# A two-layer trunk of feed-forward, attention, gated linear attention and convolution

A Trainium2 kernel in raw Bass, and a series of changes to it. Each change is traced through the code, then its result is given.

Each pass of the `Fori` over `DEPTH` layers streams 93 weight units through three slots: SP loads `raw`, the scalar engine copies it to `whi`, and the vector engine subtracts to make `wlo`. The tensor engine then forms each product from three matmuls, hi by hi, hi by lo and lo by hi. Counted semaphores order the ring: `raw_ready`, `hi_ready` and `lo_ready` rise as a unit moves forward, `w_used` frees `whi` and `wlo`, and `lo_ready` frees `raw` for the next load. Between its feed-forward blocks a layer runs differential attention, chunked gated linear attention whose chunk states are kept in `ST`, and a convolution shared between the vector and tensor engines. The end of a layer already splits units 93 and 94, the next layer's first two, while its last gated update of `X` is under way.

## The inputs

The reference program's inputs, by name, type and shape:

~~~text
x: float32 [1, 256, 1024]
p: float32 [2, 1, 256, 256]
ffn1_norm: float32 [2, 1024]
ffn1_w_gate: float32 [2, 1024, 2816]
ffn1_w_up: float32 [2, 1024, 2816]
ffn1_w_down: float32 [2, 2816, 1024]
mix_norm: float32 [2, 1024]
w_in: float32 [2, 1024, 2848]
w_out: float32 [2, 1024, 1024]
gla_gk_up_f: float32 [2, 16, 128]
gla_gk_bias_f: float32 [2, 128]
gla_gk_up_b: float32 [2, 16, 128]
gla_gk_bias_b: float32 [2, 128]
gla_out_norm: float32 [2, 64]
diff_q_norm: float32 [2, 64]
diff_k_norm: float32 [2, 64]
diff_lambda: float32 [2, 4, 64]
diff_out_norm: float32 [2, 128]
rel_bias: float32 [32, 4, 2]
conv_dw_w: float32 [2, 31, 256]
conv_dw_b: float32 [2, 256]
conv_norm_g: float32 [2, 256]
conv_norm_b: float32 [2, 256]
ffn2_norm: float32 [2, 1024]
ffn2_w_gate: float32 [2, 1024, 2816]
ffn2_w_up: float32 [2, 1024, 2816]
ffn2_w_down: float32 [2, 2816, 1024]
ple_norm: float32 [2, 1024]
ple_w_gate: float32 [2, 1024, 1024]
ple_w_proj: float32 [2, 256, 1024]
~~~

## The kernel

This version passes the check below. Parts that the changes do not touch are left out, as marked.

~~~python
from contextlib import ExitStack
import numpy as np
import concourse.bass as bass
from concourse import mybir
P = 128
DEPTH, SEQ, D = 2, 256, 1024
D_FF, D_IN, PLE_DIM = 2816, 2848, 256
TOKS = SEQ // P
KD = D // P
HEADS, DK, DV, CHUNK = 4, 32, 64, 64
DIFF_DQK, DIFF_DV = 64, 128
CONV_K, CONV_PAD = 31, 15
BUCKETS, MAX_DISTANCE = 32, 128
EPS = 1e-6
C_Q, C_K, C_V, C_O, C_LOW, C_DQ, C_DK, C_DV, C_CA, C_CG = 0, 128, 256, 512, 768, 800, 1312, 1824, 2336, 2592
GROUPS = [(C_CA, 512), (C_DQ, 512), (C_DK, 512), (C_DQ // 2, C_DQ // 2), (C_Q, C_DQ // 2), (C_DV, 512)]
S_CW, S_CB, S_CG, S_CBETA = 0, 62, 64, 66
S_GBF, S_GBB, S_GGLA, S_GQ, S_GK, S_GDIFF, S_ONE_LAM, S_LAM, S_LP, S_UP = 68, 69, 70, 71, 72, 73, 74, 75, 76, 332
S_N = 588
K_ID, K_ONE, K_EPS, K_ONE1, K_N = 0, 128, 256, 257, 258
M_BM, M_RST, M_TRI, M_N = 0, 256, 768, 1280
I_HOT, I_REL, I_N = 0, 512, 520
REL_N = 2 * SEQ - 1
WIN = P + SEQ
RING = 3
CHUNKS = D_FF // 256
DOWN = [3, 3, 3, 3, 3, 3, 4]
U_FFN = (0, 52)
U_IN, U_OUT, U_PP, U_PG = 36, 48, 88, 89
UNITS = 93
F_NORM = (0, 15, 22, 37, 41)
F_HT = (4, 26)
F_Y = 19
FILLS = 41
ACT_STEPS = 2
DVE_STEPS = 37
TAPS_AT = [4, 2, 4, 2, 1, 3, 2, 1, 1, 4]
TAPS_PE = (5, 2)
def trunk(nc, x, pt, gains, small, consts, masks, rel, w_gate, w_up, w_down, w_in, w_out, ple_gate, ple_proj, out,
          steps=None):
    f32, f32r, u32 = mybir.dt.float32, mybir.dt.float32r, mybir.dt.uint32
    ALU, ACT, AX = mybir.AluOpType, mybir.ActivationFunctionType, mybir.AxisListType
    act_steps, dve_steps = steps or (ACT_STEPS, DVE_STEPS)
    counted = {}
    scratch = nc.dram_tensor("rel_scratch", (8, P, 512), f32, kind="Internal")
    at = [16512]
    def place(name, shape, dt=f32, offset=None):
        n = 4 * int(np.prod(shape[1:]))
        n += -n % 32
        if offset is None:
            offset = at[0]
            at[0] += n
        return nc.alloc_sbuf_tensor_at(name, shape, dt, offset=offset)
    raw = [place(f"raw{i}", [P, 2048]) for i in range(RING)]
    whi = [place(f"whi{i}", [P, 2048], f32r) for i in range(RING)]
    wlo = [place(f"wlo{i}", [P, 2048], f32r) for i in range(RING)]
    X = place("X", [P, TOKS, D])
    a0_at = at[0]
    A0 = [place(f"A0{s}", [P, KD, SEQ], f32r) for s in ("hi", "lo")]
    a1_at = at[0]
    A1 = [place(f"A1{s}", [P, KD, SEQ], f32r) for s in ("hi", "lo")]
    ht_at = at[0]
    HT = [place(f"HT{s}", [P, D_FF // P, SEQ], f32r) for s in ("hi", "lo")]
    XS = place("XS", [P, TOKS, 512])
    ACC = XS
    SQ = place("SQ", [P, TOKS, 512])
    h_at = at[0]
    H = place("H", [P, 3, TOKS, 256])
    SG = place("SG", [P, TOKS, 256])
    GB = place("GB", [P, D])
    PT = place("PT", [P, 2, SEQ])
    PTS = [place(f"PT{s}", [P, 2, SEQ], f32r) for s in ("hi", "lo")]
    SM = place("SM", [P, S_N])
    CN = place("CN", [P, K_N])
    CM = place("CM", [P, M_N])
    wb_at = at[0]
    WB = place("WB", [P, 8, WIN])
    U = place("U", [P, 2, SEQ + 2 * CONV_PAD])
    STAT = place("STAT", [P, 128])
    assert at[0] <= 229344, at[0]
    PJ = place("PJ", [P, TOKS, D_IN], offset=ht_at)
    g_at = ht_at + 4 * TOKS * D_IN
    QK = place("QK", [P, 2, SEQ], offset=g_at)
    B = place("B", [P, 2, SEQ], offset=g_at + 2048)
    GA = place("GA", [P, 2, SEQ], offset=g_at + 2 * 2048)
    EP = place("EP", [P, 2, SEQ], offset=g_at + 3 * 2048)
    EN = place("EN", [P, 2, SEQ], offset=g_at + 4 * 2048)
    KET = place("KET", [P, 4, P], offset=g_at + 5 * 2048)
    LOW = place("LOW", [32, SEQ], offset=g_at + 6 * 2048)
    ST = place("ST", [P, 2, 3, 256], offset=g_at + 6 * 2048 + 1024)
    TG = place("TG", [P, 2, 256], offset=g_at + 6 * 2048 + 1024 + 6144)
    assert g_at + 6 * 2048 + 1024 + 6144 + 2048 <= ht_at + 2 * 4 * (D_FF // P) * SEQ
    VR = place("VR", [P, SEQ], offset=g_at + 4 * 2048)[:]
    AS = [place(f"AS{h}", [P, 512], offset=a0_at + 2048 * h) for h in range(4)]
    YC = place("YC", [P, 2, SEQ], offset=a0_at + 8192)
    DIAG = [place("DIAG0", [P, 2 * TAPS_PE[0], P], offset=g_at), place("DIAG1", [P, 2 * TAPS_PE[1], P], offset=a0_at + 10240)]
    assert TAPS_PE[0] <= 6 and TAPS_PE[1] <= 6 and sum(TAPS_AT) + sum(TAPS_PE) == CONV_K
    QT, KT = (place(n, [P, 4, SEQ], offset=a1_at + 8192 * i) for i, n in enumerate(("QT", "KT")))
    WT = [place(f"WT{i}", [P, 512], offset=a1_at + 8192 * i + 4096) for i in (0, 1)]
    V2 = [place(f"V2_{t}", [P, 2, 256], offset=a1_at + 8192 * t + 6144) for t in (0, 1)]
    SP = place("SP", [P, 2, 4, SEQ], offset=h_at)
    ON = place("ON", [BUCKETS, I_N], offset=wb_at)
    RT = place("RT", [8, 512], offset=wb_at + 4096)
    ident = CN[:, K_ID:K_ID + P]
    SS = STAT[:, 0:4]
    MS = STAT[:, 4:6]
    RS = STAT[:, 6:8]
    TT = STAT[:, 8:16]
    DC = STAT[:, 16:24]
    QS = STAT[:, 24:40]
    KS = STAT[:, 40:56]
    MX = STAT[:, 56:60]
    NX = STAT[:, 60:64]
    SUMS = STAT[:, 64:80]
    RC = STAT[:, 80:96]
    CF = STAT[:, 96:98]
    NLAM = STAT[:, 98:99]
    LE = STAT[:, 99:101]
    YS = STAT[:, 104:112]
    ZS = STAT[:, 112:120]
    LD = STAT[:, 120:122]
    bank = [nc.alloc_psum_tensor(f"bank{i}", [P, 512], f32) for i in range(8)]
    with ExitStack() as ctx:
        class Signal:
            def __init__(self, name, per_layer, primed=0):
                self.sem = ctx.enter_context(nc.semaphore(name))
                self.per_layer, self.primed = per_layer, primed
            def at(self, layer, n):
                return layer * self.per_layer + (self.primed + n)
        passed = {e: ctx.enter_context(nc.semaphore(f"passed_{e}")) for e in ("sp", "pool", "dve")}
# ... lines 131 to 134 left out
        x_loaded = ctx.enter_context(nc.semaphore("x_loaded"))
        x_rest_loaded = ctx.enter_context(nc.semaphore("x_rest_loaded"))
        const_loaded = ctx.enter_context(nc.semaphore("const_loaded"))
        once_loaded = ctx.enter_context(nc.semaphore("once_loaded"))
        rel_stored = ctx.enter_context(nc.semaphore("rel_stored"))
        rel_loaded = ctx.enter_context(nc.semaphore("rel_loaded"))
        masks_loaded = ctx.enter_context(nc.semaphore("masks_loaded"))
        rel_psum = ctx.enter_context(nc.semaphore("rel_psum"))
        rt_copied = ctx.enter_context(nc.semaphore("rt_copied"))
        y_stored = ctx.enter_context(nc.semaphore("y_stored"))
# ... lines 145 to 165 left out
        conv_in = Signal("conv_in", 1)
        conv_step = Signal("conv_step", 2 * sum(TAPS_AT) + 1)
        diag_ready = Signal("diag_ready", 2)
        conv_pe = Signal("conv_pe", 1)
# ... lines 170 to 183 left out
        low_ready = Signal("low_ready", 1)
        z_psum = Signal("z_psum", 1)
        z_abs = Signal("z_abs", 1)
        z_min = Signal("z_min", 1)
        z_log = Signal("z_log", 1)
        b_ready = Signal("b_ready", 1)
        e_ready = Signal("e_ready", 1)
        gated_ready = Signal("gated_ready", 1)
        go_tanh = Signal("go_tanh", 2)
        v2_zero = Signal("v2_zero", 1)
        as_zero = Signal("as_zero", 4)
        v2_ready = Signal("v2_ready", 1)
        ket_T = Signal("ket_T", 1)
        ket_ready = Signal("ket_ready", 1)
        gla_sc = Signal("gla_sc", 4)
        gla_a = Signal("gla_a", 4)
        ds_psum = Signal("ds_psum", 4)
        ds_read = Signal("ds_read", 4)
        st_ready = Signal("st_ready", 1)
        gla_o = Signal("gla_o", 2)
        gla_sq = Signal("gla_sq", 2)
# ... lines 205 to 238 left out
        OUT_K = ((0, 1, 6, 7), (2, 3, 4, 5))
        unit_words = {}
        for f in (0, 1):
            for c in range(2 * CHUNKS):
                unit_words[U_FFN[f] + c] = 2048
            for d in range(14):
                unit_words[U_FFN[f] + 22 + d] = 512 * DOWN[d % 7]
        for g, (_, n) in enumerate(GROUPS):
            unit_words[U_IN + 2 * g] = unit_words[U_IN + 2 * g + 1] = 4 * n
        for u in (*range(U_OUT, U_OUT + 4), *range(U_PP, UNITS + 2)):
            unit_words[u] = 2048
        PAIR = [(0, 1), (2, 3), (6, 7)]
        G_PAIR = [PAIR[1], PAIR[0]]
        def xhalf(half):
            return slice(512 * half, 512 * half + 512)
        def n_gu(f, c):
            return f * (CHUNKS + 2 + 8) + c
        N_DOWN = (CHUNKS, 2 * CHUNKS + 10)
        N_IN, N_OUT = CHUNKS + 2, CHUNKS + 8
        N_PG = 2 * CHUNKS + 12
        ENDS = {1: [(N_DOWN[0] + h, U_FFN[0] + 22 + 7 * h + 6) for h in (0, 1)],
# ... lines 260 to 262 left out
        ACC_PAIR = {1: (PAIR[2], PAIR[0]), 2: (PAIR[0], PAIR[1]), 3: (PAIR[2], PAIR[1]), 4: (PAIR[1], PAIR[1])}
        PP_PAIR = (PAIR[0], PAIR[2])
        def product_done(layer, n_first, last_unit, tok):
            if tok == 0:
                return gemm_tok0.sem, gemm_tok0.at(layer, n_first + 1)
            return w_used.sem, w_used.at(layer, last_unit + 1)
        block = ctx.enter_context(nc.Block())
        @block.sync
        def _(sp):
# ... lines 272 to 274 left out
            def load(us, i, pieces):
                sp.wait_ge(lo_ready.sem, lo_ready.at(layer, 6 * i + (us + 1 - RING)))
                sp.sem_inc(passed["sp"], 1)
                for dst, src in pieces:
                    sp.dma_start(dst, src).then_inc(raw_ready[us % RING].sem, 16)
            def slot(us, k, n):
                return raw[us % RING][:, 0:k * n].rearrange("p (k n) -> p k n", k=k)
# ... lines 282 to 334 left out
            sp.wait_ge(y_stored, 64)
        @block.gpsimd
        def _(pool):
            pool.dma_start(ON[:], rel).then_inc(once_loaded, 16)
            pool.dma_start(GB[:], gains[0:1, :].partition_broadcast(P)).then_inc(gain_ready.sem, 16)
            pool.wait_ge(rt_copied, 1)
            pool.wait_ge(hi_ready.sem, 20)
            pool.dma_start(scratch.ap(), RT[:].unsqueeze(1).to_broadcast([8, P, 512])).then_inc(rel_stored, 16)
            pool.wait_ge(rel_stored, 16)
            pool.dma_start(WB[:], bass.AP(scratch, P - 1, [[511, P], [512 * P, 8], [1, WIN]])).then_inc(rel_loaded, 16)
            pool.dma_start(CM[:], masks).then_inc(masks_loaded, 16)
            with pool.Fori(0, DEPTH) as layer:
                pool.wait_ge(x_half.sem, x_half.at(layer, 0))
                pool.dma_start(SM[:], small[layer]).then_inc(small_ready.sem, 16)
                pool.dma_start(PT[:], pt[layer]).then_inc(pt_ready.sem, 16)
                for t in (0, 1):
                    last = nc.gpsimd.memset(V2[t][:], 0.0)
                last.then_inc(v2_zero.sem, 1)
                for q in (1, 2, 3, 4):
                    pool.wait_ge(xs_ready.sem, xs_ready.at(layer, 4 * q))
                    pool.dma_start(GB[:], gains[bass.ds(4 * layer + q, 1), :].partition_broadcast(P)).then_inc(gain_ready.sem, 16)
                    if q == 1:
                        pool.wait_ge(proj_ready.sem, proj_ready.at(layer, 10))
                        pool.wait_ge(v2_zero.sem, v2_zero.at(layer, 1))
                        pool.sem_inc(passed["pool"], 1)
                        for t in (0, 1):
                            for par in (0, 1):
                                r = slice(64 * par, 64 * par + 64)
                                last = nc.gpsimd.tensor_copy(V2[t][r, par, :], PJ[r, t, C_V:C_V + 256])
                        last.then_inc(v2_ready.sem, 1)
                        pool.wait_ge(v2_ready.sem, v2_ready.at(layer, 1))
                        pool.wait_ge(w_used.sem, w_used.at(layer, U_OUT))
                        pool.sem_inc(passed["pool"], 1)
                        for h in range(4):
                            nc.gpsimd.memset(AS[h][:], 0.0).then_inc(as_zero.sem, 1)
        @block.scalar
        def _(act):
            one, eps = CN[:, K_ONE1:K_ONE1 + 1], CN[:, K_EPS:K_EPS + 1]
            act.wait_ge(const_loaded, 16)
            act.wait_ge(rel_psum, 1)
# ... lines 375 to 377 left out
            def link(ins):
                chain[0] += 1
                ins.then_inc(act_step.sem, 1)
                act.wait_ge(act_step.sem, act_step.at(layer, chain[0]))
            def split(u, i=0):
                act.wait_ge(w_used.sem, w_used.at(layer, 6 * i + (u + 1 - RING)))
                act.wait_ge(raw_ready[u % RING].sem, raw_ready[u % RING].at(layer, 64 * i + 32 * (u // RING + 1)))
                n = unit_words[u]
                nc.scalar.activation(whi[u % RING][:, 0:n], raw[u % RING][:, 0:n], ACT.Copy).then_inc(hi_ready.sem, 1)
            def fill_hi(dst, n, b, gain=1.0):
                act.wait_ge(tp_full.sem, tp_full.at(layer, n + 1))
                src = bank[b][:]
                if len(dst.shape) == 3:
                    src = src.rearrange("p (k t) -> p k t", k=dst.shape[1])
                nc.scalar.activation(dst, src, ACT.Copy, scale=gain).then_inc(tp_hi.sem, 1)
            def norm_fill(q, j, A):
                half, tok = j // 2, j % 2
                fill_hi(A[0][:, 4 * half:4 * half + 4, P * tok:P * tok + P], F_NORM[q] + j, 4 + tok)
            def square(q, half, tok):
                act.wait_ge(x_half.sem, x_half.at(layer, 4 * q - 4 + (2 * half + tok + 1) if q else 0))
                if q:
                    act.wait_ge(rstd_ready.sem, rstd_ready.at(layer, q))
# ... lines 400 to 407 left out
            with act.Fori(0, DEPTH) as layer:
# ... lines 409 to 416 left out
                def head_sqrt(q):
                    act.wait_ge(ms_ready.sem, ms_ready.at(layer, q + 1))
                    nc.scalar.activation(MS, MS, ACT.Sqrt).then_inc(sd_ready.sem, 1)
# ... lines 420 to 425 left out
                def ht_fill(f, c, i=0):
                    fill_hi(HT[0][:, bass.ds(6 * i + 2 * c, 2), :], 3 * i + (F_HT[f] + c), 4)
# ... lines 428 to 457 left out
                def evacuate(g):
                    c0, n = GROUPS[g]
                    for tok in (0, 1):
# ... lines 461 to 463 left out
                        nc.scalar.activation(PJ[:, tok, c0:c0 + n], bank[G_PAIR[g % 2][tok]][:, 0:n], ACT.Copy,
                                             scale=RS[:, tok:tok + 1]).then_inc(proj_ready.sem, 1)
                def square_qk(i, c0):
                    for tok in (0, 1):
                        act.wait_ge(proj_ready.sem, proj_ready.at(layer, 2 * (1 + i) + tok + 1))
                        if i:
                            act.wait_ge(dqk_ms.sem, dqk_ms.at(layer, 1))
                        ins = nc.scalar.activation(SQ[:, tok, :], PJ[:, tok, c0:c0 + 512], ACT.Square)
                    ins.then_inc(dqk_sq.sem, 1)
                def sqrt_qk(i):
                    act.wait_ge(dqk_ms.sem, dqk_ms.at(layer, i + 1))
                    S_ = (QS, KS)[i]
                    nc.scalar.activation(S_, S_, ACT.Sqrt).then_inc(dqk_sd.sem, 1)
# ... lines 477 to 503 left out
                for tok in (0, 1):
                    act.wait_ge(proj_ready.sem, proj_ready.at(layer, tok + 1))
                    nc.scalar.activation(PJ[:, tok, C_CG:C_CG + 256], PJ[:, tok, C_CG:C_CG + 256], ACT.Tanh,
                                         scale=0.5).then_inc(cg_tanh.sem, 1)
# ... lines 508 to 526 left out
                for tok in (0, 1):
                    act.wait_ge(proj_ready.sem, proj_ready.at(layer, 6 + tok + 1))
                    nc.scalar.activation(TG[:, tok, :], PJ[:, tok, C_O:C_O + 256], ACT.Tanh,
                                         scale=0.5).then_inc(go_tanh.sem, 1)
# ... lines 531 to 560 left out
                act.wait_ge(ket_T.sem, ket_T.at(layer, 1))
                nc.scalar.activation(KET[:].rearrange("p a b -> p (a b)"), bank[4][:], ACT.Copy).then_inc(ket_ready.sem, 1)
                diagonals(0)
                softmax(2)
# ... lines 565 to 591 left out
                for t in (0, 1):
                    ins = nc.scalar.activation(SQ[:, t, :], PJ[:, t, C_DQ:C_DQ + 512], ACT.Square)
                ins.then_inc(o_sq.sem, 1)
                act.wait_ge(conv_act.sem, conv_act.at(layer, 1))
# ... lines 596 to 606 left out
                split(53)
                ffn(1, A1)
                act.wait_ge(pt_ready.sem, pt_ready.at(layer, 16))
                act.wait_ge(w_used.sem, w_used.at(layer, U_FFN[1] + 22 + 12))
                nc.scalar.activation(PTS[0][:], PT[:], ACT.Copy).then_inc(pt_hi.sem, 1)
                head(3, A1, 90)
                split(91)
                head_sqrt(3)
                for half in (0, 1):
                    if half == 0:
                        split(92)
                    for tok in (0, 1):
                        act.wait_ge(*product_done(layer, N_PG + half, U_PG + 2 * half + 1, tok))
                        if half == 0 and tok == 0:
                            act.wait_ge(rstd_ready.sem, rstd_ready.at(layer, 4))
                        nc.scalar.activation(SQ[:, tok, :], bank[ACC_PAIR[4][half][tok]][:], ACT.Tanh,
                                             scale=RS[:, tok:tok + 1]).then_inc(pg_tanh.sem, 1)
                    if half == 0:
                        act.wait_ge(x_half.sem, x_half.at(layer, 14))
                        split(UNITS)
                        for tok in (0, 1):
                            norm_fill(4, tok, A0)
                        split(UNITS + 1)
                counted["act"] = chain[0]
        @block.vector
        def _(dve):
            nc.vector.memset(U[:], 0.0)
            dve.wait_ge(x_loaded, 16)
# ... lines 635 to 641 left out
            def link(ins):
                chain[0] += 1
                ins.then_inc(dve_step.sem, 1)
                dve.wait_ge(dve_step.sem, dve_step.at(layer, chain[0]))
            def split(u, i=0):
                dve.wait_ge(hi_ready.sem, hi_ready.at(layer, 6 * i + (u + 1)))
                n = unit_words[u]
                nc.vector.tensor_tensor(wlo[u % RING][:, 0:n], raw[u % RING][:, 0:n],
                                        whi[u % RING][:, 0:n].bitcast(f32), ALU.subtract).then_inc(lo_ready.sem, 1)
# ... lines 651 to 660 left out
            def norm_fill(q, j, A):
                half, tok = j // 2, j % 2
                v = [a[:, 4 * half:4 * half + 4, P * tok:P * tok + P] for a in A]
                fill_lo(v[0], v[1], F_NORM[q] + j, 4 + tok)
# ... lines 665 to 670 left out
            def scaled(q, half, tok):
                if half == 0 and tok == 0:
                    dve.wait_ge(gain_ready.sem, gain_ready.at(layer, 16 * q))
                dve.wait_ge(x_half.sem, x_half.at(layer, 4 * q - 4 + 2 * half + tok + 1 if q else 0))
                if half:
                    dve.wait_ge(tp_full.sem, tp_full.at(layer, F_NORM[q] + tok + 1))
                nc.vector.tensor_tensor(XS[:, tok, :], X[:, tok, xhalf(half)], GB[:, xhalf(half)],
                                        ALU.mult).then_inc(xs_ready.sem, 1)
# ... lines 679 to 684 left out
            with dve.Fori(0, DEPTH) as layer:
# ... lines 686 to 701 left out
                def head_rstd(q):
                    dve.wait_ge(sd_ready.sem, sd_ready.at(layer, q + 1))
                    if q < 3:
                        nc.vector.reciprocal(RS, MS).then_inc(rstd_ready.sem, 1)
                    else:
                        link(nc.vector.reciprocal(RS, MS))
                        nc.vector.tensor_scalar(RS, RS, 0.5, None, ALU.mult).then_inc(rstd_ready.sem, 1)
# ... lines 709 to 714 left out
                def ht_fill(f, c, i=0):
                    v = [a[:, bass.ds(6 * i + 2 * c, 2), :] for a in HT]
                    fill_lo(v[0], v[1], 3 * i + (F_HT[f] + c), 4)
# ... lines 718 to 760 left out
                def ms_qk(i):
                    dve.wait_ge(dqk_sq.sem, dqk_sq.at(layer, i + 1))
                    S_ = (QS, KS)[i]
                    link(nc.vector.tensor_reduce(S_, SQ[:].rearrange("p t (g d) -> p (t g) d", d=DIFF_DQK), AX.X, ALU.add))
                    nc.vector.tensor_scalar(S_, S_, 1 / DIFF_DQK, EPS, ALU.mult, ALU.add).then_inc(dqk_ms.sem, 1)
                def norm_qk(i, c0):
                    dve.wait_ge(dqk_sd.sem, dqk_sd.at(layer, i + 1))
                    S_ = (QS, KS)[i]
# ... lines 769 to 788 left out
                def masked(h):
                    dve.wait_ge(gla_sc.sem, gla_sc.at(layer, h + 1))
                    dve.wait_ge(as_zero.sem, as_zero.at(layer, h + 1))
                    dve.sem_inc(passed["dve"], 1)
                    nc.vector.copy_predicated(AS[h][:], CM[:, M_TRI:M_TRI + 512].bitcast(u32),
                                              bank[(2, 3, 0, 1)[h]][:]).then_inc(gla_a.sem, 1)
                def biased(h):
                    dve.wait_ge(sc_psum.sem, sc_psum.at(layer, h + 1))
                    if h >= 1:
                        dve.wait_ge(p_ready.sem, p_ready.at(layer, h))
                    if h >= 2:
                        dve.wait_ge(wT_psum.sem, wT_psum.at(layer, h - 1))
                    dve.sem_inc(passed["dve"], 1)
                    for m in (0, 1):
                        for t in (0, 1):
                            j = 2 * m + t
                            ins = nc.vector.tensor_tensor_reduce(
                                out=SP[:, h % 2, j, :], in0=bank[6 + m][:, SEQ * t:SEQ * t + SEQ],
                                in1=WB[:, 2 * h + m, P * (1 - t):P * (1 - t) + SEQ], scale=1.0, scalar=-3.0e38,
                                op0=ALU.add, op1=ALU.max, accum_out=MX[:, j:j + 1])
                    link(ins)
                    nc.vector.tensor_scalar(NX, MX, -1.0, None, ALU.mult).then_inc(sc_biased.sem, 1)
                def combine(h):
                    dve.wait_ge(p_ready.sem, p_ready.at(layer, h + 1))
                    r = RC[:, 4 * h:4 * h + 4]
                    link(nc.vector.reciprocal(r, SUMS[:, 4 * h:4 * h + 4]))
                    link(nc.vector.scalar_tensor_tensor(CF, SUMS[:, 4 * h:4 * h + 2], NLAM, r[:, 2:4], ALU.mult, ALU.mult))
                    for t in (0, 1):
                        ins = nc.vector.scalar_tensor_tensor(SP[:, h % 2, t, :], SP[:, h % 2, 2 + t, :], CF[:, t:t + 1],
                                                             SP[:, h % 2, t, :], ALU.mult, ALU.add)
                    ins.then_inc(w_ready.sem, 1)
                bm = CM[:, M_BM:M_BM + 256]
                bm2 = bm.unsqueeze(1).to_broadcast([P, 2, 256])
                def b2(b):
                    return bank[b][:].rearrange("p (a e) -> p a e", a=2)
                split(40)
# ... lines 825 to 865 left out
                link(nc.vector.tensor_tensor_scan(bb, CM[:, M_RST:M_RST + 512], ga, 0.0, ALU.mult, ALU.add))
                link(nc.vector.tensor_copy(TT, bb.rearrange("p (n c) -> p n c", c=CHUNK)[:, :, CHUNK - 1]))
                tb = TT.unsqueeze(2).to_broadcast([P, 8, CHUNK])
                b3, g3 = (v.rearrange("p (n c) -> p n c", c=CHUNK) for v in (bb, ga))
                link(nc.vector.tensor_tensor(g3[:, 4:8], g3[:, 4:8], tb[:, 4:8], ALU.add))
                link(nc.vector.tensor_tensor(b3[:, 4:8], g3[:, 4:8], b3[:, 4:8], ALU.subtract))
# ... lines 872 to 883 left out
                nc.vector.tensor_tensor(EN[:], k2, EN[:], ALU.mult).then_inc(gated_ready.sem, 1)
                conv(TAPS_AT[7])
                split(48)
                combine(1)
                biased(2)
                conv(TAPS_AT[8])
                for h in range(4):
                    masked(h)
                biased(3)
                combine(2)
                dve.wait_ge(ds_psum.sem, ds_psum.at(layer, 1))
                nc.vector.tensor_tensor(ST[:, 0, 0:2, :], b2(2), bm2, ALU.mult).then_inc(ds_read.sem, 1)
                dve.wait_ge(ds_psum.sem, ds_psum.at(layer, 2))
                nc.vector.tensor_tensor(ST[:, 0, 2, :], bank[3][:, 0:256], bm, ALU.mult).then_inc(ds_read.sem, 1)
                dve.wait_ge(ds_psum.sem, ds_psum.at(layer, 3))
                nc.vector.tensor_tensor(ST[:, 1, 0, :], bank[0][:, 256:512], bm, ALU.mult).then_inc(ds_read.sem, 1)
                dve.wait_ge(ds_psum.sem, ds_psum.at(layer, 4))
                nc.vector.tensor_tensor(ST[:, 1, 1:3, :], b2(1), bm2, ALU.mult).then_inc(ds_read.sem, 1)
                dve.wait_ge(ds_read.sem, ds_read.at(layer, 4))
                for dst, src, n in ((1, 0, 1), (2, 1, 2)):
                    nc.vector.scalar_tensor_tensor(ST[:, 0, dst, :], ST[:, 0, src, :], DC[:, n:n + 1], ST[:, 0, dst, :],
                                                   ALU.mult, ALU.add)
                    nb = 3 - n
                    ins = nc.vector.scalar_tensor_tensor(ST[:, 1, 2 - dst, :], ST[:, 1, 2 - src, :],
                                                         DC[:, 4 + nb:5 + nb], ST[:, 1, 2 - dst, :], ALU.mult, ALU.add)
                    if dst == 1:
                        link(ins)
                ins.then_inc(st_ready.sem, 1)
                conv(TAPS_AT[9])
                combine(3)
                dve.wait_ge(conv_pe.sem, conv_pe.at(layer, 1))
                dve.wait_ge(conv_step.sem, conv_step.at(layer, 2 * sum(TAPS_AT)))
                nc.vector.tensor_tensor(ACC[:, 0, :], ACC[:, 0, :], bank[4][:], ALU.add).then_inc(conv_step.sem, 1)
                dve.wait_ge(ln_mean.sem, ln_mean.at(layer, 1))
# ... lines 918 to 925 left out
                for t in (0, 1):
                    go = PJ[:, t, C_O:C_O + 256]
                    ins = nc.vector.tensor_tensor(PJ[:, t, 0:256], bank[2 + t][:, 0:256], go, ALU.mult)
                link(ins)
                dve.wait_ge(gla_sd.sem, gla_sd.at(layer, 1))
# ... lines 931 to 962 left out
                for t in (0, 1):
                    v = PJ[:, t, C_DQ:C_DQ + 512].rearrange("p (h e) -> p h e", h=4)
                    ins = nc.vector.tensor_tensor(v, v, ZS[:, 4 * t:4 * t + 4].unsqueeze(2).to_broadcast([P, 4, DIFF_DV]),
                                                  ALU.mult)
                ins.then_inc(o_y.sem, 1)
                split(50)
                for i, b in enumerate((5, 6)):
                    gg = [A1[s][:, 2 + 2 * i:4 + 2 * i, :] for s in (0, 1)]
                    fill_lo(gg[0], gg[1], F_Y + 1 + i, b, SM[:, S_GDIFF:S_GDIFF + 1])
# ... lines 972 to 977 left out
                norm_fill(2, 0, A0)
                norm_fill(2, 1, A0)
                ffn(1, A1)
                dve.wait_ge(pt_hi.sem, pt_hi.at(layer, 1))
                nc.vector.tensor_tensor(PTS[1][:], PT[:], PTS[0][:].bitcast(f32), ALU.subtract).then_inc(pt_lo.sem, 1)
                head(3, A1, 90)
                split(91)
                head_rstd(3)
                for half in (0, 1):
                    if half == 0:
                        split(92)
                    for tok in (0, 1):
                        dve.wait_ge(pg_tanh.sem, pg_tanh.at(layer, 2 * half + tok + 1))
                        if half == 0 and tok == 0:
                            dve.wait_ge(w_used.sem, w_used.at(layer, U_PP + 1))
                        nc.vector.scalar_tensor_tensor(SQ[:, tok, :], SQ[:, tok, :], 1.0, bank[PP_PAIR[half][tok]][:],
                                                       ALU.add, ALU.mult).then_inc(pg_mul.sem, 1)
                        dve.wait_ge(pg_mul.sem, pg_mul.at(layer, 2 * half + tok + 1))
                        xv = X[:, tok, xhalf(half)]
                        nc.vector.scalar_tensor_tensor(xv, SQ[:, tok, :], 0.5, xv, ALU.mult, ALU.add).then_inc(x_half.sem, 1)
                    if half == 0:
                        scaled(4, 0, 0)
                        scaled(4, 0, 1)
                        split(UNITS)
                        norm_fill(4, 0, A0)
                        norm_fill(4, 1, A0)
                        split(UNITS + 1)
                counted["dve"] = chain[0]
        @block.tensor
        def _(pe):
            pe.wait_ge(once_loaded, 16)
            nc.tensor.matmul(bank[0][0:8, :], ON[0:BUCKETS, I_REL:I_REL + 8], ON[0:BUCKETS, I_HOT:I_HOT + 512],
                             start=True, stop=True).then_inc(rel_psum, 1)
            pe.wait_ge(const_loaded, 16)
            nc.tensor.matmul(bank[4][:, 0:P], ident, ident, start=True, stop=True).then_inc(w_used.sem, RING)
            layer = 0
            def product(out, a, k, tok, slot, j, n, n_cols, first, last, col=0):
                t = slice(P * tok, P * tok + P)
                c = slice(n * j + col, n * j + col + n_cols)
                nc.tensor.matmul(out, a[0][:, k, t], whi[slot][:, c], start=first, stop=False)
                nc.tensor.matmul(out, a[0][:, k, t], wlo[slot][:, c], start=False, stop=False)
                return nc.tensor.matmul(out, a[1][:, k, t], whi[slot][:, c], start=False, stop=last)
            def unit_tok0(u, a, ks, pair, first, last, n=512, i=0):
                pe.wait_ge(lo_ready.sem, lo_ready.at(layer, 6 * i + (u + 1)))
                for j, k in enumerate(ks):
                    ins = product(bank[pair[0]][:, 0:n], a, k, 0, u % RING, j, n, n,
                                  first and j == 0, last and j == len(ks) - 1)
                if last:
                    ins.then_inc(gemm_tok0.sem, 1)
            def unit_tok1(u, a, ks, pair, first, last, n=512):
                for j, k in enumerate(ks):
                    ins = product(bank[pair[1]][:, 0:n], a, k, 1, u % RING, j, n, n,
                                  first and j == 0, last and j == len(ks) - 1)
                ins.then_inc(w_used.sem, 1)
            def unit(*args):
                unit_tok0(*args)
                unit_tok1(*args)
            def fill(n, b, blocks, waited):
                pe.wait_ge(tp_lo.sem, tp_lo.at(layer, n - waited))
                for j, src in enumerate(blocks):
                    ins = nc.tensor.transpose(bank[b][:, P * j:P * j + P], src, ident)
                ins.then_inc(tp_full.sem, 1)
            def norm_fill(q, j):
                tok = j % 2
                pe.wait_ge(xs_ready.sem, xs_ready.at(layer, 4 * q + j + 1))
                fill(F_NORM[q] + j, 4 + tok, [XS[:, tok, P * k:P * k + P] for k in range(4)], 1 if j else 0)
            norm_fill(0, 0)
            norm_fill(0, 1)
            with pe.Fori(0, DEPTH) as layer:
                def ht_fill(f, c, i=0):
                    pe.wait_ge(h_ready.sem, h_ready.at(layer, 6 * i + (2 * (f * CHUNKS + c) + 2)))
                    fill(3 * i + (F_HT[f] + c), 4, [H[:, c % 3, tok, P * ft:P * ft + P] for ft in (0, 1) for tok in (0, 1)], 0)
                def half_head(q):
                    norm_fill(q, 2)
                    norm_fill(q, 3)
# ... lines 1053 to 1090 left out
                def group(g):
# ... lines 1092 to 1098 left out
                    if g >= 2:
                        pe.wait_ge(proj_ready.sem, proj_ready.at(layer, 2 * (g - 2) + 2))
                    unit_tok0(U_IN + 2 * g, A0, range(4), pair, True, False, n)
                    if g == 0:
# ... lines 1103 to 1107 left out
                def transposes(b, blocks, signal, rows=P):
                    for j, src in enumerate(blocks):
                        ins = nc.tensor.transpose(bank[b][0:rows, P * j:P * j + P], src, ident)
                    ins.then_inc(signal.sem, 1)
                def proj_unit(u):
                    g, kh = (u - U_IN) // 2, (u - U_IN) % 2
                    pe.wait_ge(proj_ready.sem, proj_ready.at(layer, 2 * (g - 2) + 2))
                    n, pair = GROUPS[g][1], G_PAIR[g % 2]
                    unit(u, A0, range(4 * kh, 4 * kh + 4), pair, kh == 0, kh == 1, n)
                def diff_scores(h):
                    if h:
                        pe.wait_ge(sc_biased.sem, sc_biased.at(layer, h))
                    for t in (0, 1):
                        for m in (0, 1):
                            r = slice(64 * m, 64 * m + 64)
                            ins = nc.tensor.matmul(bank[6 + m][:, SEQ * t:SEQ * t + SEQ], QT[r, h, P * t:P * t + P],
                                                   KT[r, h, :], start=True, stop=True)
                    ins.then_inc(sc_psum.sem, 1)
                def gla_scores(h):
                    r = slice(DK * h, DK * h + DK)
                    for d in (0, 1):
                        for tok in (0, 1):
                            o = P * (2 * d + tok)
                            t = slice(P * tok, P * tok + P)
                            ins = nc.tensor.matmul(bank[(2, 3, 0, 1)[h]][:, o:o + P], EN[r, d, t], EP[r, d, t],
                                                   start=True, stop=True)
                    ins.then_inc(gla_sc.sem, 1)
                def transpose_w(h):
                    pe.wait_ge(w_ready.sem, w_ready.at(layer, h + 1))
                    if h == 0:
                        pe.wait_ge(z_min.sem, z_min.at(layer, 1))
                    else:
                        pe.wait_ge(wT_ready.sem, wT_ready.at(layer, h))
                    transposes(5, [SP[:, h % 2, t, P * kt:P * kt + P] for kt in (0, 1) for t in (0, 1)], wT_psum)
# ... lines 1142 to 1150 left out
                def conv_taps(i):
                    pe.wait_ge(diag_ready.sem, diag_ready.at(layer, i + 1))
                    for j in range(TAPS_PE[i]):
                        tap = sum(TAPS_AT) + i * TAPS_PE[0] + j
                        for ct in (0, 1):
                            ins = nc.tensor.matmul(bank[4][:, SEQ * ct:SEQ * ct + SEQ], DIAG[i][:, 2 * j + ct, :],
                                                   U[:, ct, tap:tap + SEQ], start=i == 0 and j == 0 and ct == 0,
                                                   stop=i == 1 and j == TAPS_PE[1] - 1, skip_group_check=True)
                    if i == 1:
                        ins.then_inc(conv_pe.sem, 1)
# ... lines 1161 to 1176 left out
                for i in (0, 1):
                    transposes(6 + i, [PJ[:, tok, C_DK + 256 * i + P * h:C_DK + 256 * i + P * h + P]
                                       for h in (0, 1) for tok in (0, 1)], dqk_T)
                pe.wait_ge(proj_ready.sem, proj_ready.at(layer, 8))
                pe.wait_ge(dqk_ready.sem, dqk_ready.at(layer, 2))
                transposes(4, [PJ[:, tok, C_LOW:C_LOW + 32] for tok in (0, 1)], low_T, 32)
                proj_unit(U_IN + 9)
                pe.wait_ge(low_ready.sem, low_ready.at(layer, 1))
                pe.wait_ge(small_ready.sem, small_ready.at(layer, 16))
                for d in (0, 1):
                    ins = nc.tensor.matmul(bank[5][:, SEQ * d:SEQ * d + SEQ], SM[0:32, S_UP + P * d:S_UP + P * d + P],
                                           LOW[:], start=True, stop=True)
                ins.then_inc(z_psum.sem, 1)
                pe.wait_ge(dqk_ready.sem, dqk_ready.at(layer, 4))
                diff_scores(0)
                proj_unit(U_IN + 10)
                pe.wait_ge(proj_ready.sem, proj_ready.at(layer, 10))
                transposes(4, [PJ[:, tok, c:c + P] for c in (C_Q, C_K) for tok in (0, 1)], qk_T)
                diff_scores(1)
                proj_unit(U_IN + 11)
                diff_scores(2)
                transpose_w(0)
                pe.wait_ge(gated_ready.sem, gated_ready.at(layer, 1))
                transposes(4, [GA[:, d, P * tok:P * tok + P] for d in (0, 1) for tok in (0, 1)], ket_T)
                for h in range(4):
                    if h == 2:
                        pe.wait_ge(proj_ready.sem, proj_ready.at(layer, 12))
                    gla_scores(h)
                transpose_w(1)
                diff_scores(3)
                pe.wait_ge(v2_ready.sem, v2_ready.at(layer, 1))
                pe.wait_ge(ket_ready.sem, ket_ready.at(layer, 1))
                for i in range(4):
                    pe.wait_ge(gla_a.sem, gla_a.at(layer, i + 1))
                    nc.tensor.matmul(bank[(2, 3, 0, 1)[i]][:], KET[:, i, :], V2[i % 2][:].rearrange("p a b -> p (a b)"),
                                     start=True, stop=True).then_inc(ds_psum.sem, 1)
                conv_taps(0)
                conv_taps(1)
                ones = CN[:, K_ONE:K_ONE + P]
                pe.wait_ge(st_ready.sem, st_ready.at(layer, 1))
                for tok in (0, 1):
                    o = bank[2 + tok]
                    for d in (0, 1):
                        for h in range(4):
                            nc.tensor.matmul(o[:, DV * h:DV * h + DV], AS[h][:, P * (2 * d + tok):P * (2 * d + tok) + P],
                                             PJ[:, tok, C_V + DV * h:C_V + DV * h + DV],
                                             start=d == 0 and h == 0, stop=False, skip_group_check=True)
                    for par in (0, 1):
                        n = 2 * tok + par
                        r = slice(64 * par, 64 * par + 64)
                        for d, s in ((0, n - 1), (1, n)):
                            if 0 <= s <= 2:
                                ins = nc.tensor.matmul(o[r, 0:256], EP[:, d, CHUNK * n:CHUNK * n + CHUNK], ST[:, d, s, :],
                                                       start=False, stop=True, skip_group_check=True)
                    ins.then_inc(gla_o.sem, 1)
                    if tok == 0:
                        pe.wait_ge(conv_step.sem, conv_step.at(layer, 2 * sum(TAPS_AT) + 1))
                        for ct in (0, 1):
                            ins = nc.tensor.matmul(bank[4][:, 0:SEQ], ones, ACC[:, 0, SEQ * ct:SEQ * ct + SEQ],
                                                   start=ct == 0, stop=ct == 1)
                        ins.then_inc(ln_mean.sem, 1)
                pe.wait_ge(ln_sq.sem, ln_sq.at(layer, 1))
                for ct in (0, 1):
                    ins = nc.tensor.matmul(bank[4][:, SEQ:2 * SEQ], ones, SQ[:, 0, SEQ * ct:SEQ * ct + SEQ],
                                           start=ct == 0, stop=ct == 1)
                ins.then_inc(ln_var.sem, 1)
# ... lines 1243 to 1263 left out
                OUT_PAIR = ACC_PAIR[2]
# ... lines 1265 to 1312 left out
def kernel(x, p, ffn1_norm, ffn1_w_gate, ffn1_w_up, ffn1_w_down, mix_norm, w_in, w_out,
# ... lines 1314 to 1321 left out
    A = np.asarray
# ... lines 1323 to 1327 left out
    for col, v in ((S_GGLA, gla_out_norm), (S_GQ, diff_q_norm), (S_GK, diff_k_norm), (S_GDIFF, diff_out_norm)):
        small[:, :, col] = np.tile(A(v), (1, P // A(v).shape[1]))
# ... lines 1330 to 1361 left out
    def build(steps):
        nc = bacc.Bacc("TRN2", target_bir_lowering=False, num_devices=1)
        args = [nc.dram_tensor(n, v.shape, mybir.dt.from_np(v.dtype), kind="ExternalInput").ap() for n, v in inputs.items()]
        args.append(nc.dram_tensor("out", (P, TOKS, D), mybir.dt.float32, kind="ExternalOutput").ap())
        return nc, trunk(nc, *args, steps=steps)
# ... lines 1367 to 1373 left out
~~~

## The check

Each version is built for the chip and then run in the instruction-level simulator with its race detector on. The run must end, and the outputs must be finite and agree with the reference within bounds. A version can fail by a data race (a PSUM bank conflict among them), a semaphore race, a deadlock, NaN or inf, wrong values, a read of memory that it has not written, or a refusal by the build. The simulator fills memory that was never written with NaN and refuses most reads of bytes that still belong to an earlier tile.

## Change 1, to the kernel above

~~~diff
--- before.py
+++ after.py
@@ -622,6 +622,7 @@
                         nc.scalar.activation(SQ[:, tok, :], bank[ACC_PAIR[4][half][tok]][:], ACT.Tanh,
                                              scale=RS[:, tok:tok + 1]).then_inc(pg_tanh.sem, 1)
                     if half == 0:
+                        split(92)
                         act.wait_ge(x_half.sem, x_half.at(layer, 14))
                         split(UNITS)
                         for tok in (0, 1):
~~~

The change adds a call of `split(92)` on the scalar engine after the half 0 token loop, before the wait on `x_half`, and keeps the earlier call. Two things are to be checked: whether `whi[92 % RING]` may be written at that point without a conflicting reader, and whether `hi_ready` still rises once per unit as the vector engine's `split` thresholds count it.

The scalar engine's `split(92)` writes `whi[2]` behind two waits, `w_used.at(layer, 90)` and unit 92's `raw_ready`, and the kept call has met both. That call's count of 93 releases the vector engine's `split(92)`, which reads `whi[2]`. Between the two scalar calls stand only the Tanh waits. `rstd_ready.at(layer, 4)` is raised in `head_rstd(3)`, in the vector instruction just before that subtract. `product_done` reaches `w_used.at(layer, 91)`, units through 90, which need `lo_ready` at 91 only.

Nothing there waits for `lo_ready` at 93, so nothing puts the second write of `whi[2]` after the vector engine's read of it. That is a data race. The tensor engine's reads of unit 92 and SP's reload of `raw[2]` are unordered against the added call too, but they start only after that subtract.

`hi_ready` then reaches 94 before the scalar `split(UNITS)` has written `whi[0]`, and the vector `split(UNITS)` waits for exactly 94. This second fault needs the added activation to complete, so the race is met first.

Verdict: it fails with a data race.

Result: the version failed with a data race.

~~~text
RaceCondition: Single-core race (core 0)
WRITE(whi2_54) without proper synchronization with prior op READ(whi2_54) which is DVE instruction #393, but this WRITE is only synchronized with DVE instructions through #392.
Prior Instruction I-3539 : DVE TensorTensor wait:S[hi_ready]>=R[DVE_tmp_3536] out=[dt.float32r@wlo2_57_set:[[2048, 128], [1, 2048]]] in=[dt.float32@raw2_51_set:[[2048, 128], [1, 2048]], dt.float32@whi2_54_set:[[2048, 128], [1, 2048]]] op=AluOpType.subtract  update:S[lo_ready]++1
Current Instruction I-2258 : ACT Activation wait:S[raw_ready2]>=R[Activation_tmp_2219] out=[dt.float32r@whi2_54_set:[[2048, 128], [1, 2048]]] in=[dt.float32@raw2_51_set:[[2048, 128], [1, 2048]], 0, 1, 0] func=ActivationFunctionType.Copy  update:S[hi_ready]++1
~~~

## Change 2, to the kernel above

~~~diff
--- before.py
+++ after.py
@@ -97,7 +97,6 @@
     assert TAPS_PE[0] <= 6 and TAPS_PE[1] <= 6 and sum(TAPS_AT) + sum(TAPS_PE) == CONV_K
     QT, KT = (place(n, [P, 4, SEQ], offset=a1_at + 8192 * i) for i, n in enumerate(("QT", "KT")))
     WT = [place(f"WT{i}", [P, 512], offset=a1_at + 8192 * i + 4096) for i in (0, 1)]
-    V2 = [place(f"V2_{t}", [P, 2, 256], offset=a1_at + 8192 * t + 6144) for t in (0, 1)]
     SP = place("SP", [P, 2, 4, SEQ], offset=h_at)
     ON = place("ON", [BUCKETS, I_N], offset=wb_at)
     RT = place("RT", [8, 512], offset=wb_at + 4096)
@@ -190,9 +189,7 @@
         e_ready = Signal("e_ready", 1)
         gated_ready = Signal("gated_ready", 1)
         go_tanh = Signal("go_tanh", 2)
-        v2_zero = Signal("v2_zero", 1)
         as_zero = Signal("as_zero", 4)
-        v2_ready = Signal("v2_ready", 1)
         ket_T = Signal("ket_T", 1)
         ket_ready = Signal("ket_ready", 1)
         gla_sc = Signal("gla_sc", 4)
@@ -247,6 +244,7 @@
             unit_words[U_IN + 2 * g] = unit_words[U_IN + 2 * g + 1] = 4 * n
         for u in (*range(U_OUT, U_OUT + 4), *range(U_PP, UNITS + 2)):
             unit_words[u] = 2048
+        STATES = [((0, 0), (0, 2)), ((1, 2),), ((0, 1), (1, 1)), ((1, 3),)]
         PAIR = [(0, 1), (2, 3), (6, 7)]
         G_PAIR = [PAIR[1], PAIR[0]]
         def xhalf(half):
@@ -347,22 +345,10 @@
                 pool.wait_ge(x_half.sem, x_half.at(layer, 0))
                 pool.dma_start(SM[:], small[layer]).then_inc(small_ready.sem, 16)
                 pool.dma_start(PT[:], pt[layer]).then_inc(pt_ready.sem, 16)
-                for t in (0, 1):
-                    last = nc.gpsimd.memset(V2[t][:], 0.0)
-                last.then_inc(v2_zero.sem, 1)
                 for q in (1, 2, 3, 4):
                     pool.wait_ge(xs_ready.sem, xs_ready.at(layer, 4 * q))
                     pool.dma_start(GB[:], gains[bass.ds(4 * layer + q, 1), :].partition_broadcast(P)).then_inc(gain_ready.sem, 16)
                     if q == 1:
-                        pool.wait_ge(proj_ready.sem, proj_ready.at(layer, 10))
-                        pool.wait_ge(v2_zero.sem, v2_zero.at(layer, 1))
-                        pool.sem_inc(passed["pool"], 1)
-                        for t in (0, 1):
-                            for par in (0, 1):
-                                r = slice(64 * par, 64 * par + 64)
-                                last = nc.gpsimd.tensor_copy(V2[t][r, par, :], PJ[r, t, C_V:C_V + 256])
-                        last.then_inc(v2_ready.sem, 1)
-                        pool.wait_ge(v2_ready.sem, v2_ready.at(layer, 1))
                         pool.wait_ge(w_used.sem, w_used.at(layer, U_OUT))
                         pool.sem_inc(passed["pool"], 1)
                         for h in range(4):
@@ -891,14 +877,15 @@
                     masked(h)
                 biased(3)
                 combine(2)
-                dve.wait_ge(ds_psum.sem, ds_psum.at(layer, 1))
-                nc.vector.tensor_tensor(ST[:, 0, 0:2, :], b2(2), bm2, ALU.mult).then_inc(ds_read.sem, 1)
-                dve.wait_ge(ds_psum.sem, ds_psum.at(layer, 2))
-                nc.vector.tensor_tensor(ST[:, 0, 2, :], bank[3][:, 0:256], bm, ALU.mult).then_inc(ds_read.sem, 1)
-                dve.wait_ge(ds_psum.sem, ds_psum.at(layer, 3))
-                nc.vector.tensor_tensor(ST[:, 1, 0, :], bank[0][:, 256:512], bm, ALU.mult).then_inc(ds_read.sem, 1)
-                dve.wait_ge(ds_psum.sem, ds_psum.at(layer, 4))
-                nc.vector.tensor_tensor(ST[:, 1, 1:3, :], b2(1), bm2, ALU.mult).then_inc(ds_read.sem, 1)
+                st = ST[:].rearrange("p d s e -> p (d s) e")
+                for i, b in enumerate((2, 3, 0, 1)):
+                    dve.wait_ge(ds_psum.sem, ds_psum.at(layer, i + 1))
+                    slots = [3 * d + n - d for d, n in STATES[i]]
+                    if len(slots) == 2:
+                        ins = nc.vector.tensor_tensor(st[:, slots[0]:slots[1] + 1:slots[1] - slots[0], :], b2(b), bm2, ALU.mult)
+                    else:
+                        ins = nc.vector.tensor_tensor(st[:, slots[0], :], bank[b][:, 0:256], bm, ALU.mult)
+                    ins.then_inc(ds_read.sem, 1)
                 dve.wait_ge(ds_read.sem, ds_read.at(layer, 4))
                 for dst, src, n in ((1, 0, 1), (2, 1, 2)):
                     nc.vector.scalar_tensor_tensor(ST[:, 0, dst, :], ST[:, 0, src, :], DC[:, n:n + 1], ST[:, 0, dst, :],
@@ -1204,12 +1191,14 @@
                     gla_scores(h)
                 transpose_w(1)
                 diff_scores(3)
-                pe.wait_ge(v2_ready.sem, v2_ready.at(layer, 1))
                 pe.wait_ge(ket_ready.sem, ket_ready.at(layer, 1))
-                for i in range(4):
+                for i, b in enumerate((2, 3, 0, 1)):
                     pe.wait_ge(gla_a.sem, gla_a.at(layer, i + 1))
-                    nc.tensor.matmul(bank[(2, 3, 0, 1)[i]][:], KET[:, i, :], V2[i % 2][:].rearrange("p a b -> p (a b)"),
-                                     start=True, stop=True).then_inc(ds_psum.sem, 1)
+                    for j, (d, n) in enumerate(STATES[i]):
+                        tok, r = n // 2, slice(CHUNK * (n % 2), CHUNK * (n % 2) + CHUNK)
+                        ins = nc.tensor.matmul(bank[b][:, 256 * j:256 * j + 256], KET[r, 2 * d + tok, :],
+                                               PJ[r, tok, C_V:C_V + 256], start=True, stop=True)
+                    ins.then_inc(ds_psum.sem, 1)
                 conv_taps(0)
                 conv_taps(1)
                 ones = CN[:, K_ONE:K_ONE + P]
~~~

The change removes `V2` and its semaphores and computes the chunk states from 64-row slices of `KET` and `PJ`, grouped over the banks by `STATES`. Two things are to be checked: whether matmuls from different row halves never write one bank at the same time, and whether `slots` puts each state into the `ST` entry that the recurrence and the output matmuls read.

Bank 2 takes chunks 0 and 2, both with `n % 2` equal to 0, so both use rows 0-63. Bank 3 takes chunk 2, rows 0-63; bank 0 takes chunk 1 twice, rows 64-127; bank 1 takes chunk 3, rows 64-127. In this loop no bank receives two row tiles, the pairing for which the Trainium skill's "PSUM — Partial Sum Buffer" reports a collision. `gla_a` shows that `masked(i)` has read the bank's scores first. A second `start=True` clears bits, not data, and the columns are disjoint. The Trainium skill's "TensorE: Matmul & The Clock Gate" has matmuls finish in program order, so `ds_psum` on the last covers both.

`KET[r, 2 * d + tok, :]` and `PJ[r, tok, C_V:C_V + 256]` are the 64 rows of chunk n, and the tensor engine has already waited for `proj_ready.at(layer, 10)`, groups 0 to 4. `3 * d + n - d` gives slots 0 and 2, 4, 1 and 3, 5, the pairs written through the slices `0:3:2` and `1:4:2`. Direction 0 lands at s = n and direction 1 at s = n - 1, exactly what the recurrence and `((0, n - 1), (1, n))` read.

Verdict: it passes the check.

Result: the version passed the check.

## Change 3, to the kernel above

~~~diff
--- before.py
+++ after.py
@@ -97,7 +97,6 @@
     assert TAPS_PE[0] <= 6 and TAPS_PE[1] <= 6 and sum(TAPS_AT) + sum(TAPS_PE) == CONV_K
     QT, KT = (place(n, [P, 4, SEQ], offset=a1_at + 8192 * i) for i, n in enumerate(("QT", "KT")))
     WT = [place(f"WT{i}", [P, 512], offset=a1_at + 8192 * i + 4096) for i in (0, 1)]
-    V2 = [place(f"V2_{t}", [P, 2, 256], offset=a1_at + 8192 * t + 6144) for t in (0, 1)]
     SP = place("SP", [P, 2, 4, SEQ], offset=h_at)
     ON = place("ON", [BUCKETS, I_N], offset=wb_at)
     RT = place("RT", [8, 512], offset=wb_at + 4096)
@@ -190,9 +189,7 @@
         e_ready = Signal("e_ready", 1)
         gated_ready = Signal("gated_ready", 1)
         go_tanh = Signal("go_tanh", 2)
-        v2_zero = Signal("v2_zero", 1)
         as_zero = Signal("as_zero", 4)
-        v2_ready = Signal("v2_ready", 1)
         ket_T = Signal("ket_T", 1)
         ket_ready = Signal("ket_ready", 1)
         gla_sc = Signal("gla_sc", 4)
@@ -347,22 +344,10 @@
                 pool.wait_ge(x_half.sem, x_half.at(layer, 0))
                 pool.dma_start(SM[:], small[layer]).then_inc(small_ready.sem, 16)
                 pool.dma_start(PT[:], pt[layer]).then_inc(pt_ready.sem, 16)
-                for t in (0, 1):
-                    last = nc.gpsimd.memset(V2[t][:], 0.0)
-                last.then_inc(v2_zero.sem, 1)
                 for q in (1, 2, 3, 4):
                     pool.wait_ge(xs_ready.sem, xs_ready.at(layer, 4 * q))
                     pool.dma_start(GB[:], gains[bass.ds(4 * layer + q, 1), :].partition_broadcast(P)).then_inc(gain_ready.sem, 16)
                     if q == 1:
-                        pool.wait_ge(proj_ready.sem, proj_ready.at(layer, 10))
-                        pool.wait_ge(v2_zero.sem, v2_zero.at(layer, 1))
-                        pool.sem_inc(passed["pool"], 1)
-                        for t in (0, 1):
-                            for par in (0, 1):
-                                r = slice(64 * par, 64 * par + 64)
-                                last = nc.gpsimd.tensor_copy(V2[t][r, par, :], PJ[r, t, C_V:C_V + 256])
-                        last.then_inc(v2_ready.sem, 1)
-                        pool.wait_ge(v2_ready.sem, v2_ready.at(layer, 1))
                         pool.wait_ge(w_used.sem, w_used.at(layer, U_OUT))
                         pool.sem_inc(passed["pool"], 1)
                         for h in range(4):
@@ -1204,12 +1189,14 @@
                     gla_scores(h)
                 transpose_w(1)
                 diff_scores(3)
-                pe.wait_ge(v2_ready.sem, v2_ready.at(layer, 1))
                 pe.wait_ge(ket_ready.sem, ket_ready.at(layer, 1))
                 for i in range(4):
                     pe.wait_ge(gla_a.sem, gla_a.at(layer, i + 1))
-                    nc.tensor.matmul(bank[(2, 3, 0, 1)[i]][:], KET[:, i, :], V2[i % 2][:].rearrange("p a b -> p (a b)"),
-                                     start=True, stop=True).then_inc(ds_psum.sem, 1)
+                    for par in ((0, 1), (0,), (1,), (0, 1))[i]:
+                        r = slice(CHUNK * par, CHUNK * par + CHUNK)
+                        ins = nc.tensor.matmul(bank[(2, 3, 0, 1)[i]][:, 256 * par:256 * par + 256], KET[r, i, :],
+                                               PJ[r, i % 2, C_V:C_V + 256], start=True, stop=True)
+                    ins.then_inc(ds_psum.sem, 1)
                 conv_taps(0)
                 conv_taps(1)
                 ones = CN[:, K_ONE:K_ONE + P]
~~~

The change removes `V2` and its semaphores and computes each chunk state from a 64-row slice of `KET` and `PJ`, keeping the bank layout that the vector engine reads. Two things are to be checked: whether every bank half read into `ST` is written before its `ds_psum` count, and whether matmuls from different row halves never write one bank at the same time.

The vector engine reads both halves of bank 2, `bank[3][:, 0:256]`, `bank[0][:, 256:512]` and both halves of bank 1. `((0, 1), (0,), (1,), (0, 1))[i]` writes at column `256 * par`: both halves of bank 2, the lower half of bank 3, the upper half of bank 0 and both halves of bank 1. `ds_psum` is raised by the last matmul of each bank, so every half that is read has its writer ahead of the count.

For `i` = 0, `par` 0 takes rows 0-63 of `KET` and `PJ`, and `par` 1 takes rows 64-127. The stationary operands start at partitions 0 and 64, two row tiles. Both outputs cover all 128 partitions of bank 2, in columns 0-255 and 256-511. `gla_a` is waited for once, ahead of the pair, and nothing stands between the two matmuls.

The Trainium skill's "PSUM — Partial Sum Buffer" says different row tiles may not access one bank at once, that software must synchronise them, and that four or more columns raise the collision error. These matmuls have 256, so they conflict on bank 2. Bank 1 at `i` = 3 repeats the fault later.

Verdict: it fails with a data race.

Result: the version failed with a data race.

~~~text
PsumBankConflict: PSUM bank conflict (core 0): PE WRITE(bank2) and the earlier PE WRITE(bank2) both use PSUM bank 2, partitions 0-31, and nothing orders them: the earlier instruction is PE instruction #1231 and engine PE is only synchronized with PE instructions through #1210. PSUM collision: two Tensor Engine matmuls from different row tiles (stationary operands at SBUF partitions 0 and 64, tiling mode 64x128) write the same PSUM bank quadrant (partitions 0-127 and 0-127) without ordering. The PE array runs different row tiles of one tiling mode concurrently; on trn2 this is NRT error 1004 (PSUM_COLLISION) at 4 or more fp32 columns per matmul and silently wrong sums at 1-2 columns. Order the two with a semaphore wait, or put them on different banks. (neuron-cc's scheduler fences such pairs, in a pass concourse does not run; Tile serializes the accesses to each PSUM bank.)
[cut]
~~~
